# A change to a kernel

A Trainium2 kernel in Tile. Each change is traced through the code before it is run; then its result is given, and at the end why.

## The inputs

From the reference program:

~~~python
D_MODEL = 1024
BATCH = 1
SEQ = 2048
DEPTH = 1
MIX_WIDTH = D_MODEL
MLSTM_HEADS = 4
MLSTM_WIDTH = MIX_WIDTH // 2
MLSTM_V_DIM = MLSTM_WIDTH // MLSTM_HEADS
MLSTM_QK_DIM = MLSTM_V_DIM // 2
QK_WIDTH = MLSTM_HEADS * MLSTM_QK_DIM
QK_CONV = 4
CHUNK = 64
POOL_WIDTH = MIX_WIDTH - MLSTM_WIDTH
POOL_WINDOWS = (2, 4, 8, 16)
POOL_GROUPS = len(POOL_WINDOWS)
POOL_GROUP_DIM = POOL_WIDTH // POOL_GROUPS
D_FF = 2816
FFN_CONV = 3
EPS = 1e-6
SPLITS = (2 * QK_WIDTH,
          2 * QK_WIDTH + MLSTM_WIDTH,
          2 * QK_WIDTH + 2 * MLSTM_WIDTH,
          2 * QK_WIDTH + 2 * MLSTM_WIDTH + 2 * MLSTM_HEADS)
IN_WIDTH = SPLITS[-1] + POOL_WIDTH
kernel_name = "hymba_mlstm_multiscale_pool_convffn"
_drawn_inputs = setup_inputs
def setup_inputs(seed: int = 0) -> dict:
    key = jax.random.key(seed)
    ks = jax.random.split(key, 16)
    f32 = jnp.float32
    nrm = lambda k, shape, s: (jax.random.normal(k, shape, f32) * s).astype(f32)
    f_bias = jnp.broadcast_to(jnp.linspace(3.0, 6.0, MLSTM_HEADS, dtype=f32), (DEPTH, MLSTM_HEADS))
    b_gates = jnp.concatenate([nrm(ks[3], (DEPTH, MLSTM_HEADS), 0.1),
                               f_bias + nrm(ks[4], (DEPTH, MLSTM_HEADS), 0.1)], axis=-1)
    return {
        "x": nrm(ks[0], (BATCH, SEQ, D_MODEL), 1.0),
        "mix_norm": 1.0 + nrm(ks[1], (DEPTH, D_MODEL), 0.02),
        "w_in": nrm(ks[2], (DEPTH, D_MODEL, IN_WIDTH), D_MODEL ** -0.5),
        "b_gates": b_gates,
        "w_qk_conv": nrm(ks[5], (DEPTH, QK_CONV, 2 * QK_WIDTH), QK_CONV ** -0.5),
        "head_norm": 1.0 + nrm(ks[6], (DEPTH, MLSTM_WIDTH), 0.02),
        "w_pool": nrm(ks[7], (DEPTH, POOL_GROUPS, POOL_GROUP_DIM, POOL_GROUP_DIM), POOL_GROUP_DIM ** -0.5),
        "pool_scale": 1.0 + nrm(ks[8], (DEPTH, POOL_WIDTH), 0.02),
        "w_out": nrm(ks[9], (DEPTH, MIX_WIDTH, D_MODEL), MIX_WIDTH ** -0.5),
        "ffn_norm": 1.0 + nrm(ks[10], (DEPTH, D_MODEL), 0.02),
        "w_up": nrm(ks[11], (DEPTH, D_MODEL, 2 * D_FF), D_MODEL ** -0.5),
        "w_ffn_conv": nrm(ks[12], (DEPTH, FFN_CONV, 2 * D_FF), FFN_CONV ** -0.5),
        "b_ffn_conv": nrm(ks[13], (DEPTH, 2 * D_FF), 0.02),
        "w_down": nrm(ks[14], (DEPTH, D_FF, D_MODEL), D_FF ** -0.5),
        "final_norm": 1.0 + nrm(ks[15], (D_MODEL,), 0.02),
    }
def setup_inputs(seed=0):
    import zlib
    import numpy as np
    out = dict(_drawn_inputs(seed))
    spreads = {}
    factors = {'mix_norm': 3.136,
     'head_norm': 8.0,
     'pool_scale': 5.467,
     'ffn_norm': 4.608,
     'b_ffn_conv': 4.582,
     'final_norm': 2.864}
    for name, (base, spread) in spreads.items():
        noise = np.random.default_rng([zlib.crc32(name.encode()), seed]).standard_normal(out[name].shape)
        drawn = base * np.exp(spread * noise) if base else spread * noise
        out[name] = __import__('jax').numpy.asarray(drawn.astype(out[name].dtype))
    for name, factor in factors.items():
        out[name] = (out[name] * factor).astype(out[name].dtype)
    return out
~~~

## The kernel

This version passes the check below. Parts that the changes do not touch are left out, as marked.

~~~python
from contextlib import ExitStack
import concourse.bass as bass
import concourse.tile as tile
from concourse import mybir
F32 = mybir.dt.float32
F32R = mybir.dt.float32r
BF16 = mybir.dt.bfloat16
AF = mybir.ActivationFunctionType
ALU = mybir.AluOpType
AX = mybir.AxisListType
P = 128
SEQ = 2048
D = 1024
KT = D // P
BT = 512
NB = SEQ // BT
TT = BT // P
H = 4
DK = 64
DV = 128
VA = DV + 2
DFF = 2816
NJ = DFF // P
HT = 1024
HTT = HT // P
WINDOWS = (2, 4, 8, 16)
HALO = 16
EPS = 1e-6
V_MIX = 0
V_FFN = V_MIX + KT
V_HEAD = V_FFN + KT
V_PSC = V_HEAD + 4
V_QKC = V_PSC + 4
V_FC = V_QKC + 16
V_FB = V_FC + 2 * NJ * 3
V_BG = V_FB + 2 * NJ
V_N = V_BG + TT * 8
C_ID = 0
C_TRI = C_ID + P
C_TAB = C_TRI + P
# ... lines 41 to 46 stand in the diff
    def add(self, steps, every=1):
        s = [steps, every, 0]
        self.streams.append(s)
        return s
    def tick(self):
        for s in list(self.streams):
            s[2] += 1
            if s[2] >= s[1]:
                s[2] = 0
                if next(s[0], self) is self:
                    self.streams.remove(s)
    def finish(self, *which):
        while any(s in self.streams for s in which or list(self.streams)):
            for s in which or list(self.streams):
                if s in self.streams and next(s[0], self) is self:
                    self.streams.remove(s)
def trunk(tc, x, xT, w_in, w_gate, w_pool, w_out, w_up, w_down, vecs, fin, cst, out):
    nc = tc.nc
    pe, act, dve, pool, sp = nc.tensor, nc.scalar, nc.vector, nc.gpsimd, nc.sync
    def f(ap):
        return ap.bitcast(F32)
    def split_h(h, src, scale=None):
        if scale is None:
            act.copy(out=h, in_=src)
        else:
            act.activation(h, src, AF.Copy, scale=scale)
    def split_l(h, l, src, scale=None):
        if scale is None:
            dve.tensor_tensor(out=l, in0=src, in1=f(h), op=ALU.subtract)
        else:
            dve.scalar_tensor_tensor(out=l, in0=src, scalar=scale, in1=f(h), op0=ALU.mult, op1=ALU.subtract)
    def split(h, l, src, scale=None):
        split_h(h, src, scale)
        split_l(h, l, src, scale)
    def products(o, terms, first=True, last=True):
        n = len(terms)
        for i, ((lh, ll), (rh, rl)) in enumerate(terms):
            pe.matmul(o, lhsT=lh, rhs=rh, start=first and i == 0, stop=False)
            pe.matmul(o, lhsT=lh, rhs=rl, start=False, stop=False)
            pe.matmul(o, lhsT=ll, rhs=rh, start=False, stop=last and i == n - 1)
    def parts(t, *idx):
        return t[(slice(None), 0) + idx], t[(slice(None), 1) + idx]
    sides = Sides()
    tick = sides.tick
    with ExitStack() as ctx:
        con = ctx.enter_context(tc.tile_pool(name="con", bufs=1, side="left"))
        psum = ctx.enter_context(tc.tile_pool(name="ps", bufs=2, space=bass.MemoryType.PSUM))
        dram = ctx.enter_context(tc.tile_pool(name="scr", bufs=1, space=bass.MemoryType.DRAM))
        sml = ctx.enter_context(tc.tile_pool(name="sml", bufs=2, side="left"))
        ctx.enter_context(tc.manual_schedule())
        def big():
            return psum.tile([P, 512], F32, tag="big", name="big", bufs=4)
        def bank(shape):
# ... lines 100 to 110 stand in the diff
            dve.tensor_tensor(out=t, in0=y, in1=y, op=ALU.mult)
            dve.tensor_tensor(out=t, in0=t, in1=v, op=ALU.mult)
            dve.tensor_scalar(t, t, -0.5, 1.5, op0=ALU.mult, op1=ALU.add)
            dve.tensor_tensor(out=y, in0=y, in1=t, op=ALU.mult)
            return y
        vec = con.tile([P, V_N], F32, name="vec")
        ident = con.tile([P, P], F32, name="ident")
        ones = con.tile([P, 1], F32, name="ones")
# ... lines 119 to 124 stand in the diff
        units = []
        for b in range(NB):
            units += [w_in[g, kp] for g in range(4) for kp in range(KT // 2)]
            if b:
                units += [w_out[h, kp] for h in range(2) for kp in range(KT // 2)]
        units += [w_out[h, kp] for h in range(2) for kp in range(KT // 2)]
        raws, whl = {}, {}
        def w_load(n):
            if n < len(units):
                raws[n] = mix.tile([P, 2, 512], F32, tag="wraw", name="wraw", bufs=2)
                sp.dma_start(raws[n], units[n])
# ... lines 136 to 143 left out
        def project(op, evacuate, before=None):
            banks = [None] * 4
            for half in range(2):
                n = used[0]
                used[0] += 2
                step = 0
                for i in range(4):
                    if half == 0:
                        banks[i] = big()
                    for m in range(2):
                        kp = 2 * half + m
                        products(banks[i], [op(whl[n + m], kp, j, i) for j in range(2)], first=kp == 0, last=kp == KT // 2 - 1)
                        if step in (0, 3):
                            w_split_h(n + 2 + step // 3)
                        elif step in (1, 4):
                            w_split_l(n + 2 + step // 3)
                            w_load(n + 4 + step // 3)
                        if half == 1 and m == 1:
                            evacuate(i, banks[i])
                        elif before is not None and half == 1 and m == 0:
                            before(i)
                        tick()
                        step += 1
                del whl[n], whl[n + 1]
        flags = set()
# ... lines 169 to 262 stand in the diff
            pool.memset(C, 0.0)
            pool.memset(f(c_now), 0.0)
            pool.memset(m_now[:, TT:TT + 1], 0.0)
            for t in range(TT):
                pool.memset(f(va[t][:, :, :, DV:]), 0.0)
            yield
# ... lines 269 to 280 stand in the diff
                a, c = parts(hT[2 * kp + j]), parts(w, j)
                sl = slice(i * P, (i + 1) * P)
                if channels:
                    return (c[0][:, sl], c[1][:, sl]), a
                return (a[0][:, sl], a[1][:, sl]), c
# ... lines 286 to 297 stand in the diff
            qk = state["qk", b]
            for i in range(4):
# ... lines 300 to 367 stand in the diff
            yield
            dve.scalar_tensor_tensor(out=lf, in0=gt[:, :, 4:8], scalar=0.0, in1=e, op0=ALU.min, op1=ALU.subtract)
# ... lines 370 to 493 stand in the diff
                    for p in range(2):
# ... lines 495 to 504 stand in the diff
                    act.activation(junk, nums[h % 2][:, h // 2, 0:DV], AF.Square, scale=rd[:, h:h + 1], accum_out=ssq[:, h:h + 1])
                yield
                r = yield from rsqrt(ssq, H, 1.0 / DV)
                dve.tensor_tensor(out=rd, in0=rd, in1=r, op=ALU.mult)
# ... lines 509 to 514 stand in the diff
            yield from until("u", b)
            for g, win in enumerate(WINDOWS):
# ... lines 517 to 552 stand in the diff
            def op(w, kp, j, i):
                a = parts(mixT[2 * kp + j])
                sl = slice(i * P, (i + 1) * P)
                return (a[0][:, sl], a[1][:, sl]), parts(w, j)
            for hf in range(2):
                cs = slice(hf * 512, (hf + 1) * 512)
# ... lines 559 to 563 left out
                def before(t):
                    if t == 0:
                        if at is not None:
                            at(hf)
                        load(0)
                        load(1)
                def evacuate(t, o):
                    g = b * TT + t
                    dve.tensor_tensor(out=xr[t], in0=o, in1=xr[t], op=ALU.add)
                    junk = mix.tile([P, 512], BF16, tag="xjunk", name="xjunk")
                    act.activation(junk, xr[t], AF.Square, accum_out=ssq2[:, g, hf:hf + 1])
# ... lines 575 to 582 stand in the diff
                late = [sides.add(pooling(b)), sides.add(heads_out(b))]
            elif b < NB - 1:
                out_proj(b - 1)
                late = [sides.add(pooling(b)), sides.add(heads_out(b))]
            else:
                def at(hf):
                    if hf:
                        sides.add(heads_out(b))
                out_proj(b - 1, at)
                sides.finish()
# ... lines 593 to 598 stand in the diff
        def norm2(hh):
# ... lines 600 to 606 stand in the diff
                    xs[t] = ff1.tile([P, D], F32, tag="xn", name="xn", bufs=3)
                    sp.dma_start(xs[t], x2d[t0 + t])
            def scale(t):
                if t < HTT:
                    pool.tensor_scalar(xs[t], xs[t], r[:, t:t + 1], 1.0, op0=ALU.mult, op1=ALU.mult)
            for t in range(3):
# ... lines 613 to 617 left out
            for t in range(0, HTT, 2):
                yield from until("h2", hh, t // TT)
                sl = slice((t % TT) * P, (t % TT + 2) * P)
# ... lines 621 to 670 left out
        ff2 = tc.alloc_tile_pool(name="ff2", bufs=1, side="left", reuse_waits="tile")
# ... lines 672 to 685 left out
        def acc_load(hh, t):
            acc[hh, t] = ff2.tile([P, D], F32, tag=f"acc{t}", name=f"acc{t}")
# ... lines 688 to 705 left out
        def up(hh, j):
# ... lines 707 to 709 left out
            pre = [ff2.tile([P, 2 + HT], F32, tag="praw", name="praw", bufs=2) for _ in range(2)]
# ... lines 711 to 736 left out
        def down(hh, js):
            n0 = hh * NJ
            ws = [dw.pop(n0 + j) for j in js]
            ha = [acts.pop((hh, j)) for j in js]
            for t in range(HTT):
                sl = slice(t * P, (t + 1) * P)
# ... lines 743 to 749 stand in the diff
                if js[-1] == NJ - 1:
                    sides.add(final(hh, t))
        def final(hh, t):
            a = acc[hh, t]
# ... lines 754 to 760 stand in the diff
            if hh == 0:
                acc_load(1, t)
        def prepare(hh, js):
            for j in js:
                yield from down_split(hh * NJ + j)
                down_load(hh * NJ + j + 2)
# ... lines 767 to 773 left out
        for hh in range(2):
# ... lines 775 to 790 left out
def kernel(**inputs):
# ... lines 792 to 802 left out
    vecs = np.concatenate([
# ... lines 804 to 809 left out
    cst = np.zeros((P, C_N), np.float32)
    cst[:, C_ID:C_ID + P] = np.eye(P)
    cst[:, C_TRI:C_TRI + P] = np.triu(np.ones((P, P)))
    for g, win in enumerate(WINDOWS):
# ... lines 814 to 835 left out
~~~

## The check

Each version is built for the chip and then run in the instruction-level simulator with its race detector on. The run must end, and the outputs must be finite and agree with the reference within bounds. A version can fail by a data race, a semaphore race, a deadlock, NaN or inf, wrong values, a read of memory that it has not written, or a refusal by the build. The simulator fills memory that was never written with NaN and refuses most reads of bytes that still belong to an earlier tile. Tile gives a tile its slot at its first write; tiles of one tag take their slots in the order in which the code first writes them, while other ready work may be reordered; a deadlock over slots is found when the kernel is built.

## Change 1, to the kernel above

~~~diff
--- before.py
+++ after.py
@@ -41,6 +41,7 @@
 C_N = C_TAB + 4 * HALO
 GW = 32
 NTMP = 6
+NEG = -3.0e38
 class Sides:
     def __init__(self):
         self.streams = []
@@ -100,11 +101,18 @@
             return psum.tile(shape, F32, tag="mm", name="mm", bufs=2)
         def nbank(shape):
             return psum.tile(shape, F32, tag="num", name="num", bufs=2)
-        def rsqrt(ssq, n, scale):
+        def exp_ln_tables():
+            act.preload_act_table_set("natural_log_exp_and_others")
+        def wait(n):
+            for _ in range(n):
+                yield
+        def rsqrt(ssq, n, scale, tables=False):
             v = sml.tile([P, n], F32, tag=f"rv{n}", name="rv")
             t = sml.tile([P, n], F32, tag=f"rt{n}", name="rt")
             y = sml.tile([P, n], F32, tag=f"ry{n}", name="ry")
             dve.tensor_scalar(v, ssq, scale, EPS, op0=ALU.mult, op1=ALU.add)
+            if tables:
+                exp_ln_tables()
             act.activation(t, v, AF.Ln)
             act.activation(y, t, AF.Exp, scale=-0.5)
             yield
@@ -119,6 +127,7 @@
         ssq2 = con.tile([P, SEQ // P, 2], F32, name="ssq2")
         x2d = [dram.tile([P, D], F32, name=f"x2d{t}") for t in range(SEQ // P)]
         mix = tc.alloc_tile_pool(name="mix", bufs=1, side="left", reuse_waits="tile")
+        sm1 = tc.alloc_tile_pool(name="sm1", bufs=2, side="right", reuse_waits="tile")
         ph1 = tc.alloc_tile_pool(name="ph1", bufs=1, side="right", reuse_waits="tile")
         hT = [ph1.tile([P, 2, BT], F32R, name=f"hT{k}") for k in range(KT)]
         mixT = [mix.tile([P, 2, BT], F32R, name=f"mixT{k}") for k in range(KT)]
@@ -169,94 +178,114 @@
         def until(*flag):
             while flag not in flags:
                 yield
-        norm_r = {}
+        free = {"mm": 2, "num": 2, "prs": 2, "tmp": NTMP}
+        def take(ring, n=1):
+            while free[ring] < n:
+                yield
+            free[ring] -= n
+        def take_now(ring, n=1):
+            while free[ring] < n:
+                tick()
+            free[ring] -= n
+        def give(ring, n=1):
+            free[ring] += n
+        def tmp():
+            return ph1.tile([P, HALO + BT], F32, tag="tmp", name="tmp", bufs=NTMP)
+        norm_r, norm_R = {}, {}
         def norm_scale(b):
-            sq = sml.tile([P, TT, 2], F32, tag="nsq", name="nsq")
+            sq = sm1.tile([P, TT, 2], F32, tag="nsq", name="nsq")
             for t in range(TT):
                 for i in range(2):
-                    xt = ph1.tile([P, HALO + BT], F32, tag="tmp", name="tmp", bufs=NTMP)
+                    yield from take("tmp")
+                    xt = tmp()
                     sp.dma_start(xt[:, 0:512], x[(b * TT + t) * P:(b * TT + t + 1) * P, i * 512:(i + 1) * 512])
-                    yield
+                    if b or i:
+                        yield from wait(2 if b else 1)
                     junk = ph1.tile([P, 512], BF16, tag="junk", name="junk")
                     act.activation(junk, xt[:, 0:512], AF.Square, accum_out=sq[:, t, i:i + 1])
-            ssq = sml.tile([P, TT], F32, tag="nssq", name="nssq")
+                    give("tmp")
+            ssq = sm1.tile([P, TT], F32, tag="nssq", name="nssq")
             dve.tensor_tensor(out=ssq, in0=sq[:, :, 0], in1=sq[:, :, 1], op=ALU.add)
             r = yield from rsqrt(ssq, TT, 1.0 / D)
-            rs = sml.tile([P, 2, TT], F32, tag="rs", name="rs")
-            rh = sml.tile([P, TT], F32R, tag="rh", name="rh")
+            norm_r[b] = sm1.tile([P, TT], F32, tag="nr", name="nr")
+            rs = sm1.tile([P, 2, TT], F32, tag="rs", name="rs")
+            rh = sm1.tile([P, TT], F32R, tag="rh", name="rh")
+            dve.tensor_copy(norm_r[b], r)
             dve.tensor_copy(rh, r)
             dve.tensor_copy(rs[:, 0], f(rh))
             dve.tensor_tensor(out=rs[:, 1], in0=r, in1=f(rh), op=ALU.subtract)
+            yield
+            yield from take("prs")
             dg = ph1.tile([P, 2, TT, P], F32R, tag="prs", name="prs", bufs=2)
             for i in range(2):
                 dve.tensor_tensor(out=dg[:, i], in0=ident.unsqueeze(1).to_broadcast([P, TT, P]), in1=rs[:, i].unsqueeze(2).to_broadcast([P, TT, P]), op=ALU.mult)
-            yield
+            yield from wait(3)
+            yield from take("mm")
             rp = bank([P, BT])
             for i in range(2):
                 pe.matmul(rp, lhsT=ones_r, rhs=dg[:, i].rearrange("p t c -> p (t c)"), start=i == 0, stop=i == 1)
-            R = ph1.tile([P, BT], F32, tag="R", name="R")
-            act.copy(out=R, in_=rp)
-            norm_r[b] = R
-            yield
+            give("prs")
+            yield
+            norm_R[b] = ph1.tile([P, BT], F32, tag="R", name="R")
+            act.copy(out=norm_R[b], in_=rp)
+            give("mm")
         xts = {}
-        def norm_load(b, k):
+        def x_load(b, k):
             if b < NB and k < KT:
-                xts[b, k] = ph1.tile([P, BT], F32, tag="xT", name="xT", bufs=3)
+                xts[b, k] = ph1.tile([P, BT], F32, tag="xT", name="xT", bufs=2)
                 sp.dma_start(xts[b, k], xT[b, k])
-        def norm_apply(b, ks):
+        def x_split(b, ks):
             for k in ks:
-                z = ph1.tile([P, HALO + BT], F32, tag="tmp", name="tmp", bufs=NTMP)
-                zv = z[:, 0:BT]
-                dve.scalar_tensor_tensor(out=zv, in0=xts.pop((b, k)), scalar=vec[:, V_MIX + k:V_MIX + k + 1], in1=norm_r[b], op0=ALU.mult, op1=ALU.mult)
-                norm_load(b, k + 3)
-                split_h(hT[k][:, 0], zv)
-                yield
-                split_l(hT[k][:, 0], hT[k][:, 1], zv)
-                yield
-        x_first = norm_scale(0)
+                g = vec[:, V_MIX + k:V_MIX + k + 1]
+                xk = xts.pop((b, k))
+                split_h(hT[k][:, 0], xk, g)
+                yield
+                split_l(hT[k][:, 0], hT[k][:, 1], xk, g)
+                x_load(b, k + 2)
+                yield
+        sp.dma_start(vec, vecs)
+        x_load(0, 0)
+        w_load(0)
+        x_load(0, 1)
+        w_load(1)
+        exp_ln_tables()
         sp.dma_start(ident, cst[:, C_ID:C_ID + P])
-        sp.dma_start(vec, vecs)
+        dve.memset(ones, 1.0)
         ones_r = ph1.tile([P, P], F32R, name="ones_r")
-        dve.memset(ones, 1.0)
         dve.tensor_copy(ones_r, ones.to_broadcast([P, P]))
-        for _ in range(6):
-            next(x_first)
-        w_load(0)
-        w_load(1)
-        for k in range(3):
-            norm_load(0, k)
-        for _ in x_first:
-            pass
+        first = x_split(0, range(KT))
+        next(first)
         w_split_h(0)
+        next(first)
         w_split_l(0)
         w_load(2)
-        for _ in norm_apply(0, range(4)):
-            pass
+        next(first)
+        next(first)
         w_split_h(1)
         w_split_l(1)
         w_load(3)
+        sides.add(first)
         tri = ph1.tile([P, P], F32R, name="tri")
-        id4 = ph1.tile([H, H], F32R, name="id4")
-        selp = ph1.tile([H, 2, P], F32R, name="selp")
+        id16 = ph1.tile([16, 16], F32R, name="id16")
+        selp = ph1.tile([16, TT * 2, P], F32R, name="selp")
         tab = ph1.tile([P, 4, HALO], F32, name="tab")
-        zero = ph1.tile([H, P], F32, name="zero")
-        cr = ph1.tile([P, C_N - C_TRI], F32, tag="tmp", name="cr", bufs=NTMP)
-        wgr = ph1.tile([P, KT, GW], F32, tag="tmp", name="wgr", bufs=NTMP)
+        cr = tmp()
+        wgr = tmp()[:, 0:KT * 8].rearrange("p (k c) -> p k c", k=KT)
         wg = ph1.tile([P, KT, GW], F32R, name="wg")
-        wpr = ph1.tile([P, 512], F32, tag="tmp", name="wpr", bufs=NTMP)
+        wpr = tmp()[:, 0:512]
+        free["tmp"] -= 3
         wp = ph1.tile([P, 2, 512], F32R, name="wp")
         qk_halo = ph1.tile([P, 4, 3], F32, name="qk_halo")
         u = [ph1.tile([P, HALO + BT], F32, name=f"u{g}") for g in range(4)]
         C = ph1.tile([P, 2, VA], F32, name="C")
         c_now = ph1.tile([P, 2, 2, VA], F32R, tag="chl", name="chl", bufs=3)
         va = [ph1.tile([P, 2, H, VA], F32R, name=f"va{t}") for t in range(TT)]
-        m_now = sml.tile([H, TT + 1], F32, tag="mrow", name="mrow")
+        m_now = sm1.tile([1, TT + 1, H], F32, tag="mrow", name="mrow")
         def setup():
-            sp.dma_start(cr, cst[:, C_TRI:C_N])
-            sp.dma_start(wgr[:, :, 0:8], w_gate)
+            sp.dma_start(cr[:, 0:C_N - C_TRI], cst[:, C_TRI:C_N])
+            sp.dma_start(wgr, w_gate)
             sp.dma_start(wpr, w_pool)
             pool.memset(f(wg), 0.0)
-            pool.memset(zero, 0.0)
             pool.memset(qk_halo, 0.0)
             for g in range(4):
                 pool.memset(u[g][:, BT:], 0.0)
@@ -269,12 +298,13 @@
             for t in range(TT):
                 dve.tensor_copy(va[t][:, 0, :, DV:DV + 1], ones.to_broadcast([P, H, 1]))
             dve.tensor_copy(tri, cr[:, 0:P])
-            dve.tensor_copy(id4, ident[0:H, 0:H])
-            dve.tensor_copy(selp.rearrange("p a (b d) -> p (a b) d", b=2), ident[0:H, 0:H].unsqueeze(2).to_broadcast([H, H, DK]))
-            dve.tensor_copy(tab, cr[:, C_TAB - C_TRI:].rearrange("p (g c) -> p g c", g=4))
-            split(wg[:, :, 0:8], wg[:, :, 8:16], wgr[:, :, 0:8])
+            dve.tensor_copy(id16, ident[0:16, 0:16])
+            dve.tensor_copy(selp.rearrange("p a (b d) -> p (a b) d", b=2), ident[0:16, 0:16].unsqueeze(2).to_broadcast([16, 16, DK]))
+            dve.tensor_copy(tab, cr[:, C_TAB - C_TRI:C_N - C_TRI].rearrange("p (g c) -> p g c", g=4))
+            split(wg[:, :, 0:8], wg[:, :, 8:16], wgr)
             yield
             split(wp[:, 0], wp[:, 1], wpr)
+            give("tmp", 3)
             yield
         def in_op(channels):
             def op(w, kp, j, i):
@@ -286,12 +316,14 @@
             return op
         state = {}
         def gates(b):
+            take_now("mm")
             gp = bank([GW, BT])
             for k in range(KT):
                 for i in range(2):
                     pe.matmul(gp, lhsT=wg[:, k], rhs=hT[k][:, i], start=k == 0 and i == 0, stop=k == KT - 1 and i == 1)
             gl = ph1.tile([16, BT], F32, tag="gl", name="gl")
             act.copy(out=gl, in_=gp[0:16])
+            give("mm")
             state["gl", b] = gl
             tick()
         def conv(b):
@@ -300,68 +332,81 @@
                 yield from until("qkp", b, i)
                 pre, y = state.pop(("pre", b, i))
                 tap = [vec[:, V_QKC + 4 * i + n:V_QKC + 4 * i + n + 1] for n in range(4)]
-                dve.tensor_copy(pre[:, 0:3], qk_halo[:, i])
                 for n in (2, 1, 0):
                     dve.scalar_tensor_tensor(out=y, in0=pre[:, n:n + BT], scalar=tap[n], in1=y, op0=ALU.mult, op1=ALU.add)
                 dve.tensor_copy(qk_halo[:, i], pre[:, BT:BT + 3])
+                yield
                 act.activation(pre[:, 0:BT], y, AF.Sigmoid)
-                yield
+                if i == 3:
+                    exp_ln_tables()
+                yield
+                give("tmp", 2)
                 dve.scalar_tensor_tensor(out=qk[:, i], in0=y, scalar=1.0 if i < 2 else DK ** -0.5, in1=pre[:, 0:BT], op0=ALU.mult, op1=ALU.mult)
                 yield
             flags.add(("qk", b))
         def in_phase(b):
             def qk_out(i, o):
+                if b == 0:
+                    sides.finish(scale_0)
                 if i == 0:
                     state["qk", b] = ph1.tile([P, 4, BT], F32, tag="qk", name="qk")
                     sides.add(conv(b))
-                pre = ph1.tile([P, HALO + BT], F32, tag="tmp", name="tmp", bufs=NTMP)
-                y = ph1.tile([P, HALO + BT], F32, tag="tmp", name="tmp", bufs=NTMP)
-                act.copy(out=pre[:, 3:3 + BT], in_=o)
-                act.activation(y[:, 0:BT], o, AF.Copy, scale=vec[:, V_QKC + 4 * i + 3:V_QKC + 4 * i + 4])
+                take_now("tmp", 2)
+                pre, y = tmp(), tmp()
+                dve.tensor_copy(pre[:, 0:3], qk_halo[:, i])
+                dve.tensor_tensor(out=pre[:, 3:3 + BT], in0=o, in1=norm_R[b], op=ALU.mult)
+                act.activation(y[:, 0:BT], pre[:, 3:3 + BT], AF.Copy, scale=vec[:, V_QKC + 4 * i + 3:V_QKC + 4 * i + 4])
                 state["pre", b, i] = pre, y[:, 0:BT]
                 flags.add(("qkp", b, i))
             def v_out(t, o):
-                split(va[t][:, 0, :, 0:DV], va[t][:, 1, :, 0:DV], o.rearrange("p (h c) -> p h c", h=H))
+                split(va[t][:, 0, :, 0:DV], va[t][:, 1, :, 0:DV], o.rearrange("p (h c) -> p h c", h=H), norm_r[b][:, t:t + 1])
                 flags.add(("v", b, t))
             def o_out(t, o):
                 s = ph1.tile([P, 512], F32, tag=f"so{t}", name=f"so{t}")
-                act.activation(s, o, AF.Exp, scale=-1.0)
-                dve.tensor_scalar(s, s, 1.0, 1.0, op0=ALU.mult, op1=ALU.add)
-                dve.reciprocal(s, s)
+                act.activation(s, o, AF.Copy, scale=norm_r[b][:, t:t + 1])
                 state["so", b, t] = s
-                flags.add(("o", b, t))
+                if t == TT - 1:
+                    for s in range(TT):
+                        act.activation(state["so", b, s], state["so", b, s], AF.Sigmoid)
+                    exp_ln_tables()
+                    flags.add(("o", b))
             def u_out(g, o):
                 dve.tensor_copy(u[g][:, 0:HALO], u[g][:, BT:BT + HALO])
-                act.copy(out=u[g][:, HALO:], in_=o)
+                dve.tensor_tensor(out=u[g][:, HALO:], in0=o, in1=norm_R[b], op=ALU.mult)
             project(in_op(True), qk_out)
             gates(b)
             sides.add(chain(b))
             sides.add(heads(b))
             project(in_op(False), v_out)
-            if b + 1 < NB:
-                sides.add(norm_scale(b + 1))
             flags.add(("v", b))
             project(in_op(False), o_out)
             if b + 1 < NB:
-                for k in range(3):
-                    norm_load(b + 1, k)
+                sides.add(norm_scale(b + 1))
+            if b + 1 < NB:
+                for k in range(2):
+                    x_load(b + 1, k)
             def before(i):
                 if i == 0 and b + 1 < NB:
-                    sides.add(norm_apply(b + 1, range(KT)))
+                    sides.add(x_split(b + 1, range(KT)))
             project(in_op(True), u_out, before)
             flags.add(("u", b))
         def chain(b):
-            nonlocal c_now, m_now
+            nonlocal m_now
             gl = state.pop(("gl", b))
+            yield from take("mm", 2)
+            yield
             gp = bank([P, TT, 16])
             for t in range(TT):
                 pe.transpose(out=gp[:, t], in_=gl[:, t * P:(t + 1) * P], identity=ident[0:16, 0:16])
-            gt = sml.tile([P, TT, 8], F32, tag="gt", name="gt")
-            dve.tensor_tensor(out=gt, in0=gp[:, :, 8:16], in1=vec[:, V_BG:V_BG + TT * 8].rearrange("p (t c) -> p t c", t=TT), op=ALU.add)
+            yield
+            gt = sm1.tile([P, TT, 8], F32, tag="gt", name="gt")
+            dve.tensor_copy(gt, gp[:, :, 8:16])
             dve.tensor_tensor(out=gt, in0=gp[:, :, 0:8], in1=gt, op=ALU.add)
-            lf = sml.tile([P, TT, H], F32, tag="lf", name="lf")
-            lfs = sml.tile([P, 2, TT, H], F32R, tag="lfs", name="lfs")
-            e = sml.tile([P, TT, H], F32, tag="lfe", name="lfe")
+            dve.tensor_tensor(out=gt, in0=gt, in1=norm_r[b].unsqueeze(2).to_broadcast([P, TT, 8]), op=ALU.mult)
+            dve.tensor_tensor(out=gt, in0=gt, in1=vec[:, V_BG:V_BG + TT * 8].rearrange("p (t c) -> p t c", t=TT), op=ALU.add)
+            lf = sm1.tile([P, TT, H], F32, tag="lf", name="lf")
+            lfs = sm1.tile([P, 2, TT, H], F32R, tag="lfs", name="lfs")
+            e = sm1.tile([P, TT, H], F32, tag="lfe", name="lfe")
             act.activation(e, gt[:, :, 4:8], AF.Abs)
             act.activation(e, e, AF.Exp, scale=-1.0)
             act.activation(e, e, AF.Ln, bias=ones)
@@ -370,124 +415,146 @@
             split_h(lfs[:, 0], lf)
             yield
             split_l(lfs[:, 0], lfs[:, 1], lf)
-            yield
-            bp = bank([P, TT, H])
-            pe.matmul(bp, lhsT=tri, rhs=lfs[:, 0], start=True, stop=False)
-            pe.matmul(bp, lhsT=tri, rhs=lfs[:, 1], start=False, stop=True)
-            bs = sml.tile([P, TT, H], F32, tag="bs", name="bs")
-            w = sml.tile([P, TT, H], F32, tag="w", name="w")
+            yield from wait(2)
+            bp = bank([P, TT * H])
+            for i in range(2):
+                pe.matmul(bp, lhsT=tri, rhs=lfs[:, i].rearrange("p t h -> p (t h)"), start=i == 0, stop=i == 1)
+            yield
+            bs = sm1.tile([P, TT * H], F32, tag="bs", name="bs")
+            w = sm1.tile([P, TT * H], F32, tag="w", name="w")
             dve.tensor_copy(bs, bp)
-            dve.tensor_tensor(out=w, in0=gt[:, :, 0:4], in1=bs, op=ALU.subtract)
-            yield
-            wt = bank([H, TT, P])
-            for c in range(TT):
-                pe.transpose(out=wt[:, c], in_=w[:, c], identity=ident)
-            bl = bank([H, TT])
-            for c in range(TT):
-                pe.matmul(bl[:, c:c + 1], lhsT=bs[:, c], rhs=ident[:, P - 1:P], start=True, stop=True)
-            M = ph1.tile([H, TT, P], F32, tag="M", name="M")
-            mr = sml.tile([H, TT + 1], F32, tag="mrow", name="mrow")
-            yield
-            dve.tensor_copy(mr[:, 0:1], m_now[:, TT:TT + 1])
+            dve.tensor_tensor(out=w.rearrange("p (t h) -> p t h", t=TT), in0=gt[:, :, 0:4], in1=bs.rearrange("p (t h) -> p t h", t=TT), op=ALU.subtract)
+            yield from wait(2)
+            wt = bank([16, P])
+            pe.transpose(out=wt, in_=w, identity=ident)
+            bl = bank([1, 16])
+            pe.matmul(bl, lhsT=ident[:, P - 1:P], rhs=bs, start=True, stop=True)
+            yield
+            ml = sm1.tile([16, P], F32, tag="ml", name="ml", bufs=1)
+            br = sm1.tile([1, TT, H], F32, tag="br", name="br")
+            dve.tensor_tensor_scan(ml, wt, ones[0:16].to_broadcast([16, P]), initial=NEG, op0=ALU.max, op1=ALU.mult)
+            dve.tensor_copy(br.rearrange("p t h -> p (t h)"), bl)
+            yield from wait(2)
+            mp = bank([1, TT, H])
+            pe.transpose(out=mp.rearrange("p t h -> p (t h)"), in_=ml[:, P - 1:P], identity=ident[0:16, 0:16])
+            yield
+            mr = sm1.tile([1, TT + 1, H], F32, tag="mrow", name="mrow")
+            dve.tensor_copy(mr[:, 0], m_now[:, TT])
+            for h in range(H):
+                dve.tensor_tensor_scan(mr[:, 1:, h], mp[:, :, h], br[:, :, h], initial=m_now[:, TT, h:h + 1], op0=ALU.max, op1=ALU.add)
             m_now = mr
-            for c in range(TT):
-                dve.tensor_tensor_scan(M[:, c], wt[:, c], zero, initial=mr[:, c:c + 1], op0=ALU.max, op1=ALU.add)
-                dve.tensor_tensor(out=mr[:, c + 1:c + 2], in0=bl[:, c:c + 1], in1=M[:, c, P - 1:P], op=ALU.add)
-                if c == 1:
-                    yield
-            yield
-            mt = bank([P, TT, H])
-            for c in range(TT):
-                pe.transpose(out=mt[:, c], in_=M[:, c], identity=ident[0:H, 0:H])
-            em = sml.tile([P, TT, H], F32, tag="em", name="em")
-            dve.tensor_tensor(out=em, in0=mt, in1=bs, op=ALU.add)
-            act.activation(em, em, AF.Exp, scale=-1.0)
+            yield from wait(2)
+            mc = bank([16, 1])
+            pe.matmul(mc, lhsT=mr[:, 0:TT].rearrange("p t h -> p (t h)"), rhs=ones[0:1], start=True, stop=True)
+            yield
+            m = sm1.tile([16, 1], F32, tag="m", name="m")
+            ng = sm1.tile([16, P], F32, tag="ng", name="ng", bufs=1)
+            nm = ph1.tile([16, 2, P], F32R, tag="nm", name="nm")
+            er = sm1.tile([16, P], F32, tag="er", name="er", bufs=1)
+            es = ph1.tile([16, 2, P], F32R, tag="es", name="es")
+            dve.tensor_copy(m, mc)
+            dve.tensor_scalar(ng, ml, m, -1.0, op0=ALU.max, op1=ALU.mult)
+            act.activation(er, ng, AF.Exp, bias=m)
+            dve.tensor_copy(nm[:, 0], ng)
+            dve.tensor_tensor(out=nm[:, 1], in0=ng, in1=f(nm[:, 0]), op=ALU.subtract)
+            yield
+            dve.tensor_copy(es[:, 0], er)
+            dve.tensor_tensor(out=es[:, 1], in0=er, in1=f(es[:, 0]), op=ALU.subtract)
+            mt = bank([P, 16])
+            pe.transpose(out=mt, in_=ng, identity=ident[0:16, 0:16])
+            yield
+            em = sm1.tile([P, 16], F32, tag="em", name="em")
+            dve.tensor_tensor(out=em, in0=mt, in1=bs, op=ALU.subtract)
+            act.activation(em, em, AF.Exp)
+            give("mm", 2)
             state["em", b] = em
             yield
             yield from until("qk", b)
             yield from until("v", b)
-            qk = state.pop(("qk", b))
             for c in range(TT):
-                sl = slice(c * P, (c + 1) * P)
-                nm = ph1.tile([H, 2, P], F32R, tag="nm", name="nm")
-                er = ph1.tile([H, P], F32, tag="er", name="er")
-                es = ph1.tile([H, 2, P], F32R, tag="es", name="es")
-                act.activation(er, M[:, c], AF.Exp, scale=-1.0, bias=mr[:, c:c + 1])
-                dve.tensor_scalar(nm[:, 0], M[:, c], -1.0, 0.0, op0=ALU.mult, op1=ALU.add)
-                dve.scalar_tensor_tensor(out=nm[:, 1], in0=M[:, c], scalar=-1.0, in1=f(nm[:, 0]), op0=ALU.mult, op1=ALU.subtract)
-                dve.tensor_copy(es[:, 0], er)
-                dve.tensor_tensor(out=es[:, 1], in0=er, in1=f(es[:, 0]), op=ALU.subtract)
-                yield
-                mb = bank([P, H, P])
-                for h in range(H):
-                    for i in range(2):
-                        pe.matmul(mb[:, h], lhsT=id4[:, h:h + 1].to_broadcast([H, P]), rhs=nm[:, i], start=i == 0, stop=i == 1)
-                dm = ph1.tile([P, H, P], F32, tag="dm", name="dm")
-                for h in range(H):
-                    act.activation(dm[:, h], mb[:, h], AF.Exp, bias=w[:, c, h:h + 1])
-                eb = bank([P, 2, P])
-                for p in range(2):
-                    for i in range(2):
-                        pe.matmul(eb[:, p], lhsT=selp[:, p], rhs=es[:, i], start=i == 0, stop=i == 1)
-                qs = ph1.tile([P, 2, P], F32, tag="qs", name="qs")
-                qss = ph1.tile([P, 2, 2, P], F32R, tag="qss", name="qss", bufs=2)
-                dec = sml.tile([P, 2], F32, tag="dec", name="dec")
-                dve.tensor_copy(dec, eb[:, :, P - 1])
-                dve.tensor_tensor(out=qs, in0=qk[:, 0:2, sl], in1=eb, op=ALU.mult)
-                split_h(qss[:, 0], qs)
-                yield
-                ek = sml.tile([P, H], F32, tag="ek", name="ek")
-                dve.tensor_copy(ek, dm[:, :, P - 1])
-                pool.affine_select(out=dm, in_=dm, pattern=[[0, H], [1, P]], compare_op=ALU.is_ge, fill=0.0, base=0, channel_multiplier=-1)
-                split_l(qss[:, 0], qss[:, 1], qs)
-                kt = bank([P, 2, P])
-                for p in range(2):
-                    pe.transpose(out=kt[:, p], in_=qk[:, 2 + p, sl], identity=ident)
-                kw = ph1.tile([P, H, DK], F32, tag="kw", name="kw")
-                kws = ph1.tile([P, 2, 2, P], F32R, tag="kws", name="kws")
-                qks = ph1.tile([P, 2, 4, P], F32R, tag="qks", name="qks")
-                split_h(qks[:, 0], qk[:, :, sl])
-                dve.tensor_tensor(out=kw, in0=kt.rearrange("p a (b d) -> p (a b) d", b=2), in1=ek.unsqueeze(2).to_broadcast([P, H, DK]), op=ALU.mult)
-                split_h(kws[:, 0], kw.rearrange("p (a b) d -> p a (b d)", a=2))
-                yield
-                split_l(qks[:, 0], qks[:, 1], qk[:, :, sl])
-                split_l(kws[:, 0], kws[:, 1], kw.rearrange("p (a b) d -> p a (b d)", a=2))
-                yield
-                sb = [bank([P, 2, P]) for _ in range(2)]
-                for h in range(H):
-                    q = slice((h % 2) * DK, (h % 2 + 1) * DK)
-                    products(sb[h % 2][:, h // 2], [((qks[q, 0, 2 + h // 2], qks[q, 1, 2 + h // 2]), (qks[q, 0, h // 2], qks[q, 1, h // 2]))])
-                pr = ph1.tile([P, H, P], F32, tag="pr", name="pr")
-                prs = ph1.tile([P, 2, H, P], F32R, tag="prs", name="prs", bufs=2)
+                yield from chunk(b, c, w, nm, es)
+        def chunk(b, c, w, nm, es):
+            nonlocal c_now
+            qk = state["qk", b]
+            sl = slice(c * P, (c + 1) * P)
+            yield from take("mm", 2)
+            mb = bank([P, H, P])
+            for h in range(H):
+                n = c * H + h
                 for i in range(2):
-                    dve.tensor_tensor(out=pr[:, i::2], in0=sb[i], in1=dm[:, i::2], op=ALU.mult)
-                split_h(prs[:, 0], pr)
-                yield
-                c_old = c_now
-                c_now = ph1.tile([P, 2, 2, VA], F32R, tag="chl", name="chl", bufs=3)
-                cl = [nbank([P, 2, VA]) for _ in range(2)]
-                for p in range(2):
-                    products(cl[p], [(parts(kws, p), parts(va[c], slice(2 * p, 2 * p + 2)))])
-                split_l(prs[:, 0], prs[:, 1], pr)
-                state["pq", b, c] = prs, qss, c_old
-                flags.add(("pq", b, c))
-                for p in range(2):
-                    for i in range(2):
-                        q = slice(i * DK, (i + 1) * DK)
-                        dve.scalar_tensor_tensor(out=C[q, p], in0=C[q, p], scalar=dec[q, p:p + 1], in1=cl[p][q, i], op0=ALU.mult, op1=ALU.add)
-                split_h(c_now[:, 0], C)
-                yield
-                split_l(c_now[:, 0], c_now[:, 1], C)
-                if c < TT - 1:
-                    yield
+                    pe.matmul(mb[:, h], lhsT=id16[:, n:n + 1].to_broadcast([16, P]), rhs=nm[:, i], start=i == 0, stop=i == 1)
+            eb = bank([P, 2, P])
+            for p in range(2):
+                for i in range(2):
+                    pe.matmul(eb[:, p], lhsT=selp[:, 2 * c + p], rhs=es[:, i], start=i == 0, stop=i == 1)
+            qks = ph1.tile([P, 2, 4, P], F32R, tag="qks", name="qks")
+            split_h(qks[:, 0], qk[:, :, sl])
+            yield
+            dm = ph1.tile([P, H, P], F32, tag="dm", name="dm")
+            for h in range(H):
+                n = c * H + h
+                act.activation(dm[:, h], mb[:, h], AF.Exp, bias=w[:, n:n + 1])
+            qs = ph1.tile([P, 2, P], F32, tag="qs", name="qs")
+            qss = ph1.tile([P, 2, 2, P], F32R, tag="qss", name="qss", bufs=2)
+            dec = sm1.tile([P, 2], F32, tag="dec", name="dec")
+            dve.tensor_copy(dec, eb[:, :, P - 1])
+            dve.tensor_tensor(out=qs, in0=qk[:, 0:2, sl], in1=eb, op=ALU.mult)
+            split_l(qks[:, 0], qks[:, 1], qk[:, :, sl])
+            split_h(qss[:, 0], qs)
+            kt = bank([P, 2, P])
+            for p in range(2):
+                pe.transpose(out=kt[:, p], in_=qk[:, 2 + p, sl], identity=ident)
+            yield
+            ek = sm1.tile([P, H], F32, tag="ek", name="ek")
+            dve.tensor_copy(ek, dm[:, :, P - 1])
+            pool.affine_select(out=dm, in_=dm, pattern=[[0, H], [1, P]], compare_op=ALU.is_ge, fill=0.0, base=0, channel_multiplier=-1)
+            kw = ph1.tile([P, H, DK], F32, tag="kw", name="kw")
+            kws = ph1.tile([P, 2, 2, P], F32R, tag="kws", name="kws")
+            dve.tensor_tensor(out=kw, in0=kt.rearrange("p a (b d) -> p (a b) d", b=2), in1=ek.unsqueeze(2).to_broadcast([P, H, DK]), op=ALU.mult)
+            split_h(kws[:, 0], kw.rearrange("p (a b) d -> p a (b d)", a=2))
+            split_l(qss[:, 0], qss[:, 1], qs)
+            sb = [bank([P, 2, P]) for _ in range(2)]
+            for h in range(H):
+                q = slice((h % 2) * DK, (h % 2 + 1) * DK)
+                products(sb[h % 2][:, h // 2], [((qks[q, 0, 2 + h // 2], qks[q, 1, 2 + h // 2]), (qks[q, 0, h // 2], qks[q, 1, h // 2]))])
+            yield
+            split_l(kws[:, 0], kws[:, 1], kw.rearrange("p (a b) d -> p a (b d)", a=2))
+            yield from take("prs")
+            pr = ph1.tile([P, H, P], F32, tag="pr", name="pr")
+            prs = ph1.tile([P, 2, H, P], F32R, tag="prs", name="prs", bufs=2)
+            for i in range(2):
+                dve.tensor_tensor(out=pr[:, i::2], in0=sb[i], in1=dm[:, i::2], op=ALU.mult)
+            give("mm", 2)
+            split_h(prs[:, 0], pr)
+            yield
+            split_l(prs[:, 0], prs[:, 1], pr)
+            yield from take("num", 2)
+            cl = [nbank([P, 2, VA]) for _ in range(2)]
+            for p in range(2):
+                products(cl[p], [(parts(kws, p), parts(va[c], slice(2 * p, 2 * p + 2)))])
+            yield
+            c_old = c_now
+            c_now = ph1.tile([P, 2, 2, VA], F32R, tag="chl", name="chl", bufs=3)
+            for p in range(2):
+                for i in range(2):
+                    q = slice(i * DK, (i + 1) * DK)
+                    dve.scalar_tensor_tensor(out=C[q, p], in0=C[q, p], scalar=dec[q, p:p + 1], in1=cl[p][q, i], op0=ALU.mult, op1=ALU.add)
+            give("num", 2)
+            split_h(c_now[:, 0], C)
+            state["pq", b, c] = prs, qss, c_old
+            yield
+            split_l(c_now[:, 0], c_now[:, 1], C)
+            flags.add(("pq", b, c))
+            if c:
+                yield from until("h", b, c - 1)
         def heads(b):
             for c in range(TT):
                 yield from until("pq", b, c)
-                yield from until("o", b, c)
+                yield from until("o", b)
+                yield from take("num", 2)
+                yield
                 prs, qss, c_old = state.pop(("pq", b, c))
                 so, em = state["so", b, c], state["em", b]
-                den = sml.tile([P, H], F32, tag="den", name="den")
-                ssq = sml.tile([P, H], F32, tag="hssq", name="hssq")
                 nums = []
                 for i in range(2):
                     nb = nbank([P, 2, VA])
@@ -495,10 +562,16 @@
                         h, q = 2 * p + i, slice(i * DK, (i + 1) * DK)
                         products(nb[:, p], [(parts(prs, h), parts(va[c], h)),
                                             ((qss[q, 0, p], qss[q, 1, p]), (c_old[q, 0, p], c_old[q, 1, p]))])
-                    act.activation(den[:, i::2], nb[:, :, DV], AF.Abs)
                     nums.append(nb)
-                dve.tensor_tensor(out=den, in0=den, in1=em[:, c], op=ALU.max)
-                rd = sml.tile([P, H], F32, tag="rd", name="rd")
+                give("prs")
+                flags.add(("h", b, c))
+                yield
+                den = sm1.tile([P, H], F32, tag="den", name="den")
+                ssq = sm1.tile([P, H], F32, tag="hssq", name="hssq")
+                rd = sm1.tile([P, H], F32, tag="rd", name="rd")
+                for i in range(2):
+                    act.activation(den[:, i::2], nums[i][:, :, DV], AF.Abs)
+                dve.tensor_tensor(out=den, in0=den, in1=em[:, c * H:(c + 1) * H], op=ALU.max)
                 dve.reciprocal(rd, den)
                 for h in range(H):
                     junk = ph1.tile([P, P], BF16, tag="hjunk", name="hjunk")
@@ -509,6 +582,7 @@
                 for h in range(H):
                     s = so[:, h * P:(h + 1) * P]
                     dve.scalar_tensor_tensor(out=s, in0=nums[h % 2][:, h // 2, 0:DV], scalar=rd[:, h:h + 1], in1=s, op0=ALU.mult, op1=ALU.mult)
+                give("num", 2)
                 yield
             flags.add(("hs", b))
         def pooling(b):
@@ -517,36 +591,47 @@
                 s, m, lo = u[g], 1, HALO - win + 1
                 while m < win:
                     lo += m
-                    n = ph1.tile([P, HALO + BT], F32, tag="tmp", name="tmp", bufs=NTMP)
+                    yield from take("tmp")
+                    n = tmp()
                     pool.tensor_tensor(out=n[:, lo:], in0=s[:, lo:], in1=s[:, lo - m:HALO + BT - m], op=ALU.add)
+                    if m > 1:
+                        give("tmp")
                     s, m = n, 2 * m
                     yield
+                yield from take("prs")
                 if b == 0:
                     dve.tensor_tensor(out=s[:, HALO:2 * HALO], in0=s[:, HALO:2 * HALO], in1=tab[:, g], op=ALU.mult)
-                d = ph1.tile([P, HALO + BT], F32, tag="tmp", name="tmp", bufs=NTMP)
-                dve.scalar_tensor_tensor(out=d[:, 0:BT], in0=s[:, HALO:], scalar=1.0 / win, in1=u[g][:, HALO:], op0=ALU.mult, op1=ALU.subtract)
+                dve.scalar_tensor_tensor(out=s[:, HALO:], in0=s[:, HALO:], scalar=1.0 / win, in1=u[g][:, HALO:], op0=ALU.mult, op1=ALU.subtract)
                 ds_ = ph1.tile([P, 2, BT], F32R, tag="prs", name="prs", bufs=2)
-                split_h(ds_[:, 0], d[:, 0:BT])
-                yield
-                split_l(ds_[:, 0], ds_[:, 1], d[:, 0:BT])
-                yield
+                split_h(ds_[:, 0], s[:, HALO:])
+                yield
+                split_l(ds_[:, 0], ds_[:, 1], s[:, HALO:])
+                give("tmp")
+                yield from wait(2)
+                yield from take("num")
                 o = nbank([P, BT])
                 gs = slice(g * P, (g + 1) * P)
                 products(o, [((wp[:, 0, gs], wp[:, 1, gs]), parts(ds_))])
+                give("prs")
+                yield
                 split_h(mixT[4 + g][:, 0], o, vec[:, V_PSC + g:V_PSC + g + 1])
                 yield
                 split_l(mixT[4 + g][:, 0], mixT[4 + g][:, 1], o, vec[:, V_PSC + g:V_PSC + g + 1])
+                give("num")
                 yield
         def heads_out(b):
             yield from until("hs", b)
             hs = [state.pop(("so", b, t)) for t in range(TT)]
             for h in range(H):
+                yield from take("mm")
                 pt = bank([P, BT])
                 for t in range(TT):
                     pe.transpose(out=pt[:, t * P:(t + 1) * P], in_=hs[t][:, h * P:(h + 1) * P], identity=ident)
+                yield
                 split_h(mixT[h][:, 0], pt, vec[:, V_HEAD + h:V_HEAD + h + 1])
                 yield
                 split_l(mixT[h][:, 0], mixT[h][:, 1], pt, vec[:, V_HEAD + h:V_HEAD + h + 1])
+                give("mm")
                 yield
         def out_proj(b, at=None):
             xr = {}
@@ -575,8 +660,8 @@
                     sp.dma_start(x2d[g][:, cs], xr[t])
                     load(t + 2)
                 project(op, evacuate, before)
-        sides.add(norm_apply(0, range(4, KT)))
         sides.add(setup())
+        scale_0 = sides.add(norm_scale(0))
         for b in range(NB):
             in_phase(b)
             if b == 0:
@@ -593,6 +678,7 @@
                 sides.add(pooling(b))
                 sides.finish()
         ph1.release()
+        sm1.release()
         ff1 = tc.alloc_tile_pool(name="ff1", bufs=1, side="right", reuse_waits="tile")
         h2 = [[ff1.tile([P, 2, 512], F32R, name=f"h2_{k}_{a}") for a in range(2)] for k in range(KT)]
         praw_halo = ff1.tile([P, 2 * NJ, 2], F32, name="praw_halo")
@@ -600,7 +686,7 @@
             t0 = hh * HTT
             s = sml.tile([P, HTT], F32, tag="s2", name="s2")
             dve.tensor_tensor(out=s, in0=ssq2[:, t0:t0 + HTT, 0], in1=ssq2[:, t0:t0 + HTT, 1], op=ALU.add)
-            r = yield from rsqrt(s, HTT, 1.0 / D)
+            r = yield from rsqrt(s, HTT, 1.0 / D, tables=True)
             xs = {}
             def fetch(t):
                 if t < HTT:
@@ -743,7 +829,7 @@
                 a = acc[hh, t]
                 for hf in range(2):
                     cs = slice(hf * 512, (hf + 1) * 512)
-                    o = nbank([P, 512])
+                    o = (nbank, bank)[hf]([P, 512])
                     products(o, [((q[:, 0, sl], q[:, 1, sl]), (w[:, 0, cs], w[:, 1, cs])) for q, w in zip(ha, ws)])
                     dve.tensor_tensor(out=a[:, cs], in0=o, in1=a[:, cs], op=ALU.add)
                     tick()
@@ -754,7 +840,7 @@
             ssq = sml.tile([P, 1], F32, tag="fssq", name="fssq")
             junk = ff2.tile([P, D], BF16, tag="y", name="y", bufs=5)
             act.activation(junk, a, AF.Square, accum_out=ssq)
-            r = yield from rsqrt(ssq, 1, 1.0 / D)
+            r = yield from rsqrt(ssq, 1, 1.0 / D, tables=hh == 0 or t == 0)
             dve.scalar_tensor_tensor(out=a, in0=a, scalar=r, in1=fing, op0=ALU.mult, op1=ALU.mult)
             g = hh * HTT + t
             sp.dma_start(out[g * P:(g + 1) * P, :], a)
~~~

### Trace

1. Hunks in order.
   - Constants: `NEG` added.
   - Helpers: `exp_ln_tables`, `wait`, and `rsqrt` with a `tables` flag.
   - Pool `sm1` added on the right, under `ph1`.
   - Counters `free`, `take`, `take_now`, `give` over rings `mm`, `num`, `prs`, `tmp`.
   - `norm_scale` takes and gives `tmp`, `prs` and `mm`, and keeps `norm_r[b]` as a column and `norm_R[b]` as a row broadcast. `norm_apply` becomes `x_split`, which splits unnormalised x times the gain into `hT`. Tag `xT` drops to bufs=2.
   - Start-up: four `next(first)` calls, then `sides.add(first)`. `id16` and a 16-row `selp` replace `id4` and `selp`. Three `tmp` tiles are reserved for `setup`.
   - `gates` and `conv` use the counters. `in_phase` multiplies by the norm at evacuation and uses Sigmoid for the o gate.
   - `chain` scans 16 rows at once. `chunk` is split out. `heads`, `pooling` and `heads_out` use the counters.
   - Driver: `setup` and `scale_0` are the streams. `sm1` is released after `ph1`. `down` alternates `num` and `mm` banks. `final` passes `tables`.

2. Tables. `preload_act_table_set("natural_log_exp_and_others")` stands before the Ln and Exp runs. The Trainium skill, on ScalarE activation tables, says that a pass of the compiler back end puts a load before every activation that needs one. A hint placed too early would therefore cost time and not change values. Values are not at stake here.

3. Normalisation moved. The row factor r multiplies x before a linear projection, so it can multiply the result instead. `qk_out` and `u_out` have tokens on the free axis and use `norm_R[b]`. `v_out` and `o_out` have tokens on partitions and use `norm_r[b][:, t:t + 1]`. `chain` multiplies the gates by `norm_r[b]` before adding the bias. The algebra holds. Who writes `norm_R[0]` before its first read? `qk_out` calls `sides.finish(scale_0)` when b is 0. That drives only `scale_0`, so does it spin on a counter? When `scale_0` starts, `tmp` has 6 - 3 = 3 free, taken one at a time, while `prs` and `mm` have 2 free each and no other holder yet. It ends.

4. Start of `hT`, block 0. The old code ran `for _ in norm_apply(0, range(4)): pass`, so hT[0] to hT[3] were complete before the first projection. The new code runs `first = x_split(0, range(KT))` by hand. `x_split` has two yields per k, one after `split_h` and one after `split_l`.
   - next 1: `split_h(hT[0][:, 0])`.
   - next 2: `split_l` of hT[0], `x_load(0, 2)`.
   - next 3: `split_h(hT[1][:, 0])`.
   - next 4: `split_l` of hT[1], `x_load(0, 3)`.

   After these, hT[0] and hT[1] are whole, and hT[2] to hT[7] are not written. `sides.add(first)` and the two later `sides.add` calls advance nothing.

5. Which parts does `project(in_op(True), qk_out)` read, and when? The loops are `for half`, `for i in range(4)`, `for m in range(2)`, with `kp = 2 * half + m`. The operand function reads `parts(hT[2 * kp + j])` for j in 0, 1.
   - half 0, i 0, m 0: kp=0 reads hT[0] and hT[1], both written. Then `w_split_h(2)`, and `tick()` gives `first` one step (every=1), which is `split_h(hT[2][:, 0])`.
   - half 0, i 0, m 1: kp=1 reads hT[2] and hT[3], parts 0 and 1. Only hT[2][:, 0] has been written. hT[2][:, 1] comes at the second tick, which stands after these matmuls. hT[3][:, 0] comes at the third and hT[3][:, 1] at the fourth.

   So three of the four operand parts are read in program order before any write.

6. Could something printed advance `first` between? `products` only issues matmuls. `evacuate` runs only with half 1, and `before` is None here. `big()` only allocates. The bodies of `w_split_h` and `w_split_l` are among the left-out lines. The old pacing fits with no hidden ticks: the old stream for k 4 to 7 needs exactly eight advances, and half 0 has exactly eight ticks before kp=2 at half 1. Later blocks agree too. `before(0)` adds `x_split(b + 1, ...)` with eight ticks left in the last projection, which completes hT[0] to hT[3]. Only block 0 enters with two tiles instead of four.

7. Can dependency tracking rescue the read? A RAW edge goes to an earlier write, and these three parts have none. The later `split_h` on hT[3] becomes a write after read. hT[3] also has no slot yet, because a slot comes at the first write. The matmul takes memory never written, which the simulator fills with NaN.

8. Remaining places: `chain` PSUM. Its `mm` order is gp, bp, wt, bl, mp, mc, mt over two slots. wt is read by the scan into `ml` before mp is written. bl is read into `br` before mc. mp is read by the four scans before mt. In `chunk` the order is mb, eb, kt, sb, sb: mb is read into `dm` before kt, eb into `dec` and `qs` before the first sb, and kt into `kw` before the second. No slot cycle.

9. Counters. `chunk` holds two `mm` and waits for `prs`, while `norm_scale` holds one `prs` and waits for `mm`. The other `prs` may be held by the previous chunk. `norm_scale(b + 1)` is added only after `o_out` has set `("o", b)`, so `heads` can run and give that `prs`, needing only `num`. `pooling` gives its `prs` once it has one `num`. The cycle opens.

10. Gate algebra. `ng` is -max(ml, m), `er` is exp(ng + m), and `em` is exp(ng - b). These match the old -M, exp(m - M) and exp(-(M + b)). The carried state is max(mp, m) + br, as before. Each scan has one PSUM tensor input or two: `mp` is in PSUM and `br` in SBUF, within the one-PSUM-input rule that the Trainium skill gives for VectorE. `id16` columns and `selp` rows 2c+p match row order (t, h).

11. `down` alternates `nbank` and `bank`. Both tags hold one bank per tile with two buffers, and each `o` is consumed at once by the add. Nothing arises.

12. Weighing. The one finding is in the first projection of block 0: the second step's matmuls read hT[2][:, 1] and both halves of hT[3] ahead of their first writes. It depends on program order alone, so it holds on every schedule, and it comes before every other changed computation that could go wrong. The forecast is a refused read of unwritten memory. NaN spreading onward would be its consequence if the read itself were let through.

Verdict before the run: it reads memory that it has not written, or goes out of bounds (chance of passing: 5 in 100).

### Result

The version read memory that it had not written, or went out of bounds.

~~~text
RuntimeError: Attempt to read data for sbuf tensor hT2_99 (id: 12) accessed memory that's uninitialized
~~~

## Trying a fix

Step 5 found this: `hT2_99` is hT[2], whose part 1 `kp=1` reads unwritten. Four more `next(first)` calls complete hT[2] and hT[3], leaving eight advances for half 0. As a precaution, `qk_out` also ticks until `norm_R[b]` is present.

~~~diff
--- before.py
+++ after.py
@@ -265,4 +265,6 @@
         w_split_l(1)
         w_load(3)
+        for _ in range(4):
+            next(first)
         sides.add(first)
         tri = ph1.tile([P, P], F32R, name="tri")
@@ -349,4 +351,6 @@
                 if b == 0:
                     sides.finish(scale_0)
+                while b not in norm_R:
+                    tick()
                 if i == 0:
                     state["qk", b] = ph1.tile([P, 4, BT], F32, tag="qk", name="qk")
~~~

Eight advances write hT[0] to hT[3]; the eight ticks of half 0 write the rest before kp=2. No tile is added, and tag `xT` still has a load two steps ahead. The wait in `qk_out` does nothing once `norm_R[b]` exists, and otherwise lets its stream proceed. What remains is a late first write in the reworked streams, such as `tmp` or `qk`, which the first fault would have hidden. A pass is somewhat likelier than not. Chance of passing: 66 in 100.

The patched version passed the check.

The pass confirms that eight advances before the first projection suffice in the simulator; the patched version was not run on a chip. The first hunk cures the fault and gives up only interleaving the splits of hT[2] and hT[3] with the first projection's steps. No printed message shows the entry `norm_R[b]` missing, so nothing shows the wait on it to be needed.

## Why change 1 failed

The rule comes from the code's program order: a read issued before the first write of its bytes gets no dependency on that write, and later ticks cannot move the write in front of it. The passing kernel ran `norm_apply(0, range(4))` to its end, so four tiles stood ready. On a chip the matmul would use whatever bytes lay in SBUF, so block 0 would be wrong there too.

The trace in hindsight. Steps 4 and 5 decided it, and their recount holds.

Step 10 is false in "Each scan has one PSUM tensor input or two": every added scan has exactly one, `wt` or `mp`, the other tensor being `ones` or `br` in SBUF.

Step 6 partly rested on the left-out bodies of `w_split_h` and `w_split_l`; the message bears it out, since nothing there had written hT[2][:, 1] by the time it was read. The patched version leaves the counters, the PSUM order and the gate algebra as they were and passed, which closes the doubts of steps 8 to 10 for the simulator.

To carry over. When a change alters how far a generator that writes tiles has been advanced, by hand or by ticks, before they are read, count its yields against the first consumer's tile indices, tick by tick, and check that each part is written before the statement that reads it.
